# A change to a kernel

A Trainium2 kernel in raw Bass. Each change is traced through the code before it is run; then its result is given, and at the end why.

## The inputs

From the reference program:

~~~python
D_MODEL = 1024
BATCH = 1
SEQ = 256
DEPTH = 2
N_MIXERS = 2
N_MLSTM = (DEPTH + 1) // 2
N_HGRN = DEPTH // 2
CHUNK = 64
M_HEADS = 8
M_DV = D_MODEL // M_HEADS
M_DQK = M_DV // 2
M_QK = M_HEADS * M_DQK
M_V = M_HEADS * M_DV
M_PROJ = 2 * M_QK + 2 * M_V + 2 * M_HEADS
CONV_K = 4
IGATE_CAP = 15.0
HG_EXPAND = 128
HG_HEADS = D_MODEL // HG_EXPAND
HG_DK = HG_EXPAND
HG_DV = D_MODEL // HG_HEADS
HG_PROJ = 2 * HG_HEADS * HG_DK + 2 * D_MODEL
D_FF = 2816
N_EXPERTS = 8
TOP_K = 2
D_FF_EXPERT = D_FF // 2
EPS = 1e-6
NEG = -1e30
F_FLOOR = 1e-30
DEPTH_2 = 1
MEM_LEN = 256
MOBA_HEADS = 8
MOBA_HEAD_DIM = 64
MOBA_BLOCK = 256
MOBA_TOPK = 3
FOX_HEADS = 8
FOX_HEAD_DIM = 64
MEM_HEADS = 4
MEM_HEAD_DIM = 128
Q_BLOCK = 128
ROPE_THETA = 500000.0
ROPE_FRACTION_DIV = 4
N_BRANCHES = 3
D_FF_2 = ((-((-8 * D_MODEL) // 3)) + 255) // 256 * 256
NORM_EPS = 1e-6
MOBA_WIDTH = MOBA_HEADS * MOBA_HEAD_DIM
FOX_WIDTH = FOX_HEADS * FOX_HEAD_DIM
MEM_WIDTH = MEM_HEADS * MEM_HEAD_DIM
def setup_inputs(seed=0):
    out = dict(first_inputs(seed))
    for name, value in second_inputs(seed + 1).items():
        if name != "x":
            out[name + "_2"] = value
    return out
def setup_inputs(seed=0):
    import zlib
    import numpy as np
    out = dict(_drawn_inputs(seed))
    spreads = {}
    factors = {'norm1_w': 3.685,
     'norm2_w': 2.859,
     'm_i_bias': 8.0,
     'm_conv_b': 8.0,
     'm_norm_w': 6.537,
     'h_norm_w': 4.588,
     'g_q_moba_2': 4.199,
     'g_k_moba_2': 5.651,
     'g_q_fox_2': 4.697,
     'g_k_fox_2': 4.615,
     'g_q_mem_2': 8.0,
     'g_k_mem_2': 8.0,
     'g_mem_2': 5.847,
     'b_forget_2': 32.272}
    for name, (base, spread) in spreads.items():
        noise = np.random.default_rng([zlib.crc32(name.encode()), seed]).standard_normal(out[name].shape)
        drawn = base * np.exp(spread * noise) if base else spread * noise
        out[name] = jnp.asarray(drawn.astype(out[name].dtype))
    for name, factor in factors.items():
        out[name] = (out[name] * factor).astype(out[name].dtype)
    return out
~~~

## The kernel

This version passes the check below. Parts that the changes do not touch are left out, as marked.

~~~python
from contextlib import ExitStack
import numpy as np
import concourse.bass as bass
from concourse import mybir
SEQ, D = 256, 1024
KT = D // 128
TT = SEQ // 128
M_HEADS, M_DQK, M_DV = 8, 64, 128
M_QK, M_V = M_HEADS * M_DQK, M_HEADS * M_DV
H_HEADS, H_D = 8, 128
D_FF, N_EXPERTS = 2816, 8
D_GROUP = D_FF // 2
FT = D_GROUP // 128
CONV_K = 4
EPS = 1e-6
F_FLOOR = 1e-30
# ... lines 17 to 22 stand in the diff
V_NORM1, V_NORM2, V_C, V_CONVW, V_CONVB, V_MNORM, V_LB, V_HNORM, V_GMIX, V_GMEM, V_GFFN = \
    0, 16, 32, 40, 72, 80, 88, 96, 104, 112, 120
C_ID, C_CAUSAL, C_CAUSALT, C_COS, C_SIN, C_FOX, C_RANK, C_LEVEL = 0, 128, 256, 384, 400, 416, 434, 448
C_PICK = C_LEVEL + (LEVELS + 1) * 128
C_COLS = C_PICK + 8
BRANCHES = ((0, A_HEADS, A_D, True, False), (A_HEADS, A_HEADS, A_D, True, True),
            (2 * A_HEADS, C_HEADS, C_D, False, False))
QKV_ORDER = (0, 1, 3, 4, 6, 2, 5)
NORMED = ((0, 0, A_D, 0, 0), (1, A_D, A_D, 0, 1), (3, 2 * A_D, A_D, 1, 0), (4, 3 * A_D, A_D, 1, 1),
          (6, 4 * A_D, C_D, 2, 0), (None, 4 * A_D + C_D, C_D, 2, 1))
N_NORMED = len(NORMED)
PAIR_HEADS = 2 + 2 + 1 + 2 + 2 + 1 + 2 + 1
PAIR_FFN = PAIR_HEADS + 2 + 1 + 2 + 2
PAIR_LEVELS = PAIR_FFN + 16 + 2 + 2
PAIR_MOE = PAIR_LEVELS + 2 + 2 + 1 + 2 + 1 + 2
E_PAIRS = 16
HALF_PAIRS = 16
E_GU = ((1, 2, 5), (12, 13, 16))
E_TP = ((3, 6, 6), (14, 18, 18))
E_DOWN = ((7, 9), (19, 21))
E_BACK = ((8, 10), (20, 23))
E_GATHER = (17, 22)
E_PAIRS_2 = 24
PAIR_QKV = PAIR_MOE + E_PAIRS * N_EXPERTS + 2 + 2
PAIR_ATT = PAIR_QKV + 7 + 1 + 6
PAIR_FFN2 = PAIR_ATT + 12 + 2 + 2 + 2
HEAD_OF = tuple((b, h) for b, (_, n, _, _, _) in enumerate(BRANCHES) for h in range(n))
N_HEADS = len(HEAD_OF)
OUT_OF = tuple(4 * b + (h * BRANCHES[b][2]) // 128 for b, h in HEAD_OF)
OUT_LAST = {max(g for g in range(N_HEADS) if OUT_OF[g] == n): n for n in range(12)}
def gate_units(b):
    return tuple(("g", b, c, k0) for c in range(2) for k0 in (0, 4))
def branch_units(b):
    return tuple(("b", b, c, 0) for c in range(2))
ATT_UNITS = (gate_units(0) + gate_units(1) + gate_units(2)
             + branch_units(0) + branch_units(1) + branch_units(2))
N_PAIRS = N_HEADS // 2
ATT_UNITS_IN = ((0, 1),) + tuple((u,) for u in range(2, 12))
ATT_INSIDE = 12
assert len(ATT_UNITS_IN) == N_PAIRS + 1 and len(ATT_UNITS) == ATT_INSIDE + 6
def att_bank(u):
    return 6 if u < ATT_INSIDE else (0, 2, 6)[(u - ATT_INSIDE) % 3]
FEATURE_TPS = (2, 4, 6, 8, 10, 12, 20, 22)
QK_TPS = FEATURE_TPS[-2] - 7
FEATURE_PAIRS = (2, PAIR_HEADS + 1, PAIR_FFN - 1, PAIR_LEVELS - 1,
                 PAIR_MOE - 7, PAIR_MOE + E_PAIRS * N_EXPERTS + 2 + 1,
                 PAIR_FFN2 - 5, PAIR_FFN2 - 1)
M_BEFORE = "wwaawwwwwwawawaa"
M_SLOTS = ("a", "aw", "a", "aw", "a", "aw", "w", "", "")
M_HALVES = ((0, 1), (2,), (3,), (4,), (5,), (6,), (7,), ())
M_STREAM = M_BEFORE + "".join(M_SLOTS)
assert M_STREAM.count("a") == 12 and M_STREAM.count("w") == 14
def m_bank_s(h):
    return 2 * (h % 2)
def m_bank_o(h):
    return 4 + h % 2
# ... lines 79 to 82 left out
H_PLAN = {(1, 1): ((0, "g"), (0, "r")), (2, 1): ((0, "c"),), (4, 1): ((0, 0),), (5, 0): ((0, 1),), (5, 1): ((0, 2),), (6, 0): ((0, 3),), (6, 1): ((0, 4),),
          (7, 0): ((0, 5),), (7, 1): ((0, 6),), (8, 0): ((0, 7),), (8, 1): ((1, 0),), (9, 0): ((0, 8), (1, 1)),
          (9, 1): ((1, 2),), (10, 0): ((1, 3), (0, "o")), (10, 1): ((1, 4),), (11, 0): ((1, 5),), (11, 1): ((1, 6),),
          (12, 0): ((1, 7),), (12, 1): ((1, 8),), (13, 1): ((1, "o"),), (14, 1): ((0, "t"),), (16, 1): ((1, "t"),),
          (17, 1): ((1, "g"), (1, "r")), (18, 1): ((1, "c"),)}
H_STEPS = tuple(step for at in sorted(H_PLAN) for step in H_PLAN[at])
H_ADA = (2, 3, 4, 15)
FFN_ADA = (0, 2, 4, 6, 8, 12, 14, 16)
LATE_ADA = (3, 7, 10, 13)
GATE_ADA = (3, 5, 7, 9)
H_UPDATES = tuple(step for step in H_STEPS if step[1] in range(1, 9))
assert len(LATE_ADA) + len(H_ADA) == len(FFN_ADA) == 8
def h_unit_bank(j):
    return 2 * ((PAIR_LEVELS + j % 2) % 4)
def h_step_bank(n):
    return 2 * ((PAIR_LEVELS + 2 + n % 2) % 4)
def shape_constants():
    c = np.zeros((128, C_COLS), np.float32)
    c[:, C_ID:C_ID + 128] = np.eye(128)
    row, col = np.arange(128)[:, None], np.arange(128)[None, :]
    c[:, C_CAUSAL:C_CAUSAL + 128] = np.where(col > row, -BIG, 0.0)
    c[:, C_CAUSALT:C_CAUSALT + 128] = np.where(row > col, BIG, 0.0)
    rot = A_D // 4
    half = rot // 2
    inv = (1.0 / (np.float32(500000.0) ** (np.arange(half, dtype=np.float32) * np.float32(2.0) / np.float32(rot))))
    ang = np.arange(SEQ, dtype=np.float32)[:, None] * inv.astype(np.float32)[None, :]
    for i in range(TT):
        c[:, C_COS + half * i:C_COS + half * (i + 1)] = np.cos(ang[128 * i:128 * (i + 1)])
        c[:, C_SIN + half * i:C_SIN + half * (i + 1)] = np.sin(ang[128 * i:128 * (i + 1)])
    for h in range(A_HEADS):
        for r in (h, 64 + h):
            c[r, C_FOX] = -8.0
            c[32 + r, C_FOX + 1] = 1.0
            c[32 + r, C_FOX + 2 + h] = 8.0
            c[r, C_FOX + 10 + h] = 1.0
    c[:, C_RANK:C_RANK + 8] = 8 - np.arange(8)
    for lev in range(LEVELS):
        b = 64 >> lev
        ok = (row // (2 * b) == col // (2 * b)) & (row % (2 * b) < b) & (col % (2 * b) >= b)
        c[:, C_LEVEL + 128 * lev:C_LEVEL + 128 * (lev + 1)] = ok
    c[:, C_LEVEL + 128 * LEVELS:C_PICK] = row == col
    c[:, C_PICK:C_PICK + 8] = row % 32 == np.arange(8)[None, :]
    return c
def build(nc, t, out):
    fp, fr, bf, i32 = mybir.dt.float32, mybir.dt.float32r, mybir.dt.bfloat16, mybir.dt.int32
    ALU, ACT, AX = mybir.AluOpType, mybir.ActivationFunctionType, mybir.AxisListType
    ctx = ExitStack()
    with ctx:
        ctx.enter_context(nc.allow_non_contiguous_dma(reason="small parameters"))
        def sb(name, shape, dt=fp):
            return ctx.enter_context(nc.sbuf_tensor(name, shape, dt))
        def sem(name):
            return ctx.enter_context(nc.semaphore(name))
        raw = sb("raw", [128, N_RAW, UNIT])
        whi = sb("whi", [128, N_HL, UNIT], fr)
        wlo = sb("wlo", [128, N_HL, UNIT], fr)
# ... lines 139 to 146 stand in the diff
        ones = sb("ones", [128, SEQ])
        identb = sb("identb", [128, 128], bf)
        maskb = sb("maskb", [128, 2, 128], bf)
        uptob = sb("uptob", [128, 128], bf)
        onesb = sb("onesb", [128, 128], bf)
        choiceb = sb("choiceb", [128, TT, 8], bf)
        vec = sb("vec", [128, 128])
        adab = sb("adab", [128, 96])
        mod = sb("mod", [128, 4, KT])
        cond = sb("cond", [128, KT])
        wsm = sb("wsm", [128, KT, 88])
        gains = sb("gains", [128, 4 * A_D + 2 * C_D])
        col = sb("col", [128, 304])
        crowded = sb("crowded", [128, 1], i32)
        with ExitStack() as plain:
# ... lines 162 to 171 stand in the diff
        nmx, rsum = col[:, 32:40], col[:, 40:48]
        gcol = col[:, 48:64].rearrange("p (i h) -> p i h", i=TT)
        ecol = col[:, 64:80].rearrange("p (i h) -> p i h", i=TT)
        dcol = col[:, 80:96]
        gates = col[:, 96:112].rearrange("p (i e) -> p i e", i=TT)
        bias8 = col[:, 114:118]
        lbc = col[:, 120:136]
        lgt = col[:, 136:152].rearrange("p (i e) -> p i e", i=TT)
        oh = col[:, 152:184].rearrange("p (w i e) -> p w i e", w=2, i=TT)
        lg2 = col[:, 184:200].rearrange("p (i e) -> p i e", i=TT)
        io8 = col[:, 200:208]
        mm2 = col[:, 208:224].rearrange("p (w i) -> p w i", w=8)
        scl = col[:, 224:232]
        slot_of = col[:, 272:292].rearrange("p (i e) -> p i e", i=TT)
        slot_cur = col[:, 292:296].rearrange("p (i x) -> p i x", i=TT)
        gate_cur = col[:, 296:300].rearrange("p (i x) -> p i x", i=TT)
        crowd_f = col[:, 300:301]
        idle_col = col[:, 301:302]
        ms, nt = col[:, 240:256], col[:, 256:272]
        raw_full = [sem(f"raw_full{i}") for i in range(N_RAW_E)]
        first_full = [sem(f"first_full{i}") for i in range(KT - 2)]
        first_copy, first_tp = sem("first_copy"), sem("first_tp")
        w_hi, w_lo = sem("w_hi"), sem("w_lo")
        w_used = sem("w_used")
        ada_used = sem("ada_used")
        sums_in_rows, rows_copied = sem("sums_in_rows"), sem("rows_copied")
        ada_sum, gate_in, late_gate = sem("ada_sum"), sem("gate_in"), sem("late_gate")
        ps_free = sem("ps_free")
        gate_low, up_low, gate_set = sem("gate_low"), sem("up_low"), sem("gate_set")
        silu_done, hid_done = sem("silu_done"), sem("hid_done")
        rows_in, small_in, cst_in, x_in, late_in = (sem("rows_in"), sem("small_in"), sem("cst_in"), sem("x_in"),
                                                    sem("late_in"))
        columns_in, columns_set = sem("columns_in"), sem("columns_set")
        vec_step, act_step = sem("vec_step"), sem("act_step")
        c_in, c_tp, late_small = sem("c_in"), sem("c_tp"), sem("late_small")
        cleared, ones_set, consts_set = sem("cleared"), sem("ones_set"), sem("consts_set")
        rows_t, vec_set, cond_set = sem("rows_t"), sem("vec_set"), sem("cond_set")
        x_ready, x_part, tile_used, f_high = sem("x_ready"), sem("x_part"), sem("tile_used"), sem("f_high")
        sq_done = sem("sq_done")
        ts_ready, tp_done, a_ready = sem("ts_ready"), sem("tp_done"), sem("a_ready")
        small_mm = sem("small_mm")
        g_vec, g_act = sem("g_vec"), sem("g_act")
        conv_done, ogs_set, qk_silu = sem("conv_done"), sem("ogs_set"), sem("qk_silu")
        v_set = sem("v_set")
        col_tp, cols_set = sem("col_tp"), sem("cols_set")
        m_sc, m_exp, m_pt, m_o, heads_done = (sem("m_sc"), sem("m_exp"), sem("m_pt"), sem("m_o"), sem("heads_done"))
        h_act, h_vec, f_set, u_free = sem("h_act"), sem("h_vec"), sem("f_set"), sem("u_free")
        l_kq, l_mm, l_free = sem("l_kq"), sem("l_mm"), [sem("l_free0"), sem("l_free1")]
        n_ts, n_high, h_ready = sem("n_ts"), sem("n_high"), sem("h_ready")
        mem_in, sum_clear, fox_w_set = sem("mem_in"), sem("sum_clear"), sem("fox_w_set")
        half_set, hn_half, mod_set = sem("half_set"), sem("hn_half"), sem("mod_set")
        dve_first, act_first = sem("dve_first"), sem("act_first")
        head_out = sem("head_out")
        tile_low, kv_in = sem("tile_low"), sem("kv_in")
        at_clear = sem("at_clear")
        tokens_set, crowd_set = sem("tokens_set"), sem("crowd_set")
        pick_set, place_tp, place_set = sem("pick_set"), sem("place_tp"), sem("place_set")
        e_gather, e_high, e_in = sem("e_gather"), sem("e_high"), sem("e_in")
        e_silu, e_prod, e_tp, e_hidden = sem("e_silu"), sem("e_prod"), sem("e_tp"), sem("e_hidden")
        e_set, e_low, e_back = sem("e_set"), sem("e_low"), sem("e_back")
        e_hh, t_split, t_back = sem("e_hh"), sem("t_split"), sem("t_back")
        parts_set = sem("parts_set")
        fcum_set, qk_ready, qk_set = sem("fcum_set"), sem("qk_ready"), sem("qk_set")
        fox_set = sem("fox_set")
        t_s, t_max, t_exp, t_p, t_tp, t_pt, t_o, t_y = (sem("t_s"), sem("t_max"), sem("t_exp"), sem("t_p"),
                                                        sem("t_tp"), sem("t_pt"), sem("t_o"), sem("t_y"))
        g_tanh = sem("g_tanh")
        root_in, root_out = sem("root_in"), sem("root_out")
        out_ready, out_done = sem("out_ready"), sem("out_done")
        def tok(ap):
            return ap.rearrange("p (i n) -> p i n", i=TT)
        qk = Z[:, 0:2048].rearrange("p (k t) -> p k t", k=KT)
        vx = Z[:, 2048:2048 + TT * M_HEADS * 129].rearrange("p (i h e) -> p i h e", i=TT, h=M_HEADS)
        og = tok(Z[:, 4352:6400])
        em = Z[:, 6400:7168].rearrange("p (b n) -> p b n", b=2)
        pt = Z[:, 7168:7936].rearrange("p (b n) -> p b n", b=2)
        rows = Z[0:8, 7936:7936 + 8 * SEQ].rearrange("p (r t) -> p r t", r=8)
        high_row = Z[64:72, 7936 + 6 * SEQ:7936 + 7 * SEQ]
        hv = tok(Z[:, 2048:4096])
        at = Z[:, 6400:8448].rearrange("p (g n) -> p g n", g=16)
        ax = Z[:, 8448:9472].rearrange("p (h n) -> p h n", h=H_HEADS)
        flatA = AF[:, :, :].rearrange("p k t -> p (k t)")
        flatT = TS[:, :, :].rearrange("p i n -> p (i n)")
        hq, hk, hb = acc[:, 0, :], acc[:, 1, :], acc[:, 2, :]
        def h_decay(j, c):
            if j == 0:
                return flatA[:, 1024 * c:1024 * c + 1024]
            n = 1024 >> j
            base = 2048 - (4096 >> j)
            return hb[:, base + c * n:base + (c + 1) * n]
        Y = tok(Z[:, 0:2048])
        sil = Z[:, 2048:3072].rearrange("p (b n) -> p b n", b=2)
        hid = Z[:, 3072:4096].rearrange("p (b n) -> p b n", b=2)
        fwb = GB[:, 0, :]
        late_sums = Z[:, 0:2048]
        e_hid = acc[:, 1, :].rearrange("p (b j n) -> p b j n", b=2, j=TT)
        e_out_h, e_out_l = tok(z_back[:, 0:2048]), tok(z_back[:, 2048:4096])
        chosen, place = tok(z_back[:, 4096:4608]), tok(z_back[:, 4608:5120])
# ... lines 270 to 275 stand in the diff
        raw_ffn = raw_at[0:N_RAW] + [Z[:, 4096 + UNIT * i:4096 + UNIT * (i + 1)] for i in range(3)]
        qkv = Z[:, 0:7168].rearrange("p (j i n) -> p j i n", j=7, i=TT)
        mkv = Z[:, 7168:9216].rearrange("p (j i n) -> p j i n", j=2, i=TT)
        prb = Z[:, 9216:10240].rearrange("p (b n) -> p b n", b=2)
        pts = GB[:, 0, :].rearrange("p (b n) -> p b n", b=2)
        fox_w_high, fox_w_low = (a[:, 0:2, :].rearrange("p k t -> p (k t)")[:, 0:40 * KT]
                                 .rearrange("p (k n) -> p k n", k=KT) for a in (HH, HL))
        gate_at = [[qkv[:, 0], qkv[:, 1]], [qkv[:, 3], qkv[:, 4]], [qkv[:, 6], mkv[:, 0]]]
        fox_l = t_high[:, :, :].rearrange("p i n -> p (i n)").rearrange("p (h t) -> p h t", h=A_HEADS)
        fox_r = t_low[:, 0, 512:768]
        fcum_high = t_low[:, 0, 768:1024]
        fcum = TS[:, 1, 768:1024]
        frow = TS[0:40, 1, :].rearrange("p (r t) -> p r t", r=4)
        def wview(w):
            return w.rearrange("(k p) n -> p k n", p=128)
        ada_w = [t["ada_w"][l].rearrange("(k p) n -> k p n", p=128) for l in range(2)]
        m_in, m_out = wview(t["m_w_in"][0]), wview(t["m_w_out"][0])
        h_in, h_out = wview(t["h_w_in"][0]), wview(t["h_w_out"][0])
        w_in2, w_mkv, w_out2 = wview(t["w_in_2"][0]), wview(t["w_mem_kv_2"][0]), wview(t["w_out_2"][0])
        w_br = [wview(t[n][0]) for n in ("w_br_moba_2", "w_br_fox_2", "w_br_mem_2")]
        M_GATES = 2 * M_QK + 2 * M_V
        F_LOGIT = 6 * 512
        Q_MEM = F_LOGIT + A_HEADS
# ... lines 299 to 306 stand in the diff
                self.free_at = {}
            def next_raw(self):
                s = self.slot
                self.slot = (s + 1) % self.depth
                self.uses[s] = self.uses[s] + 1
                return s, self.uses[s] * 16
            def deeper(self):
                assert self.slot == 0
                self.depth, self.at = N_RAW_E, raw_ffn
            def shallow(self):
                assert self.slot < N_RAW
                self.depth, self.at = N_RAW, raw_at
            def next_unit(self):
                u, h = self.unit, self.hl
                self.unit, self.hl = u + 1, (h + 1) % N_HL
                return u, h
            def next_pair(self):
                p, b = self.pair, self.pb
                self.pair, self.pb = p + 1, (b + 1) % 4
# ... lines 326 to 332 stand in the diff
                w.free_at = {(w.slot + k) % w.depth: (w_lo, w.unit - w.depth + k + 1) for k in range(w.depth)}
                return w
        COLS = [(256 * c, min(256, D_GROUP - 256 * c)) for c in range(6)]
        KS = [(4 * g, min(4, FT - 4 * g)) for g in range(3)]
        JOBS = [KT * COLS[j // 2][1] for j in range(12)] + [512 * KS[j % 3][1] for j in range(6)]
        E_COLS = [(512 * c, min(512, D_GROUP - 512 * c)) for c in range(3)]
        E_JOBS = [4 * E_COLS[j // 4][1] for j in range(12)] + JOBS[12:]
        LEAD = 2
        def at_least(eng, s, v):
            if not isinstance(v, int) or v > 0:
                eng.wait_ge(s, v)
        block = ctx.enter_context(nc.Block())
        @block.sync
        def _(sp):
            w = Walk()
            def load(w, src, n, view):
                slot, _ = w.next_raw()
                if slot in w.free_at:
                    s, v = w.free_at[slot]
                    sp.wait_ge(s, v)
                sp.dma_start(view(w.at[slot][:, 0:n]), src).then_inc(raw_full[slot], 16)
                return slot
            def t_unit(w, wm, c0, n):
                slot = load(w, wm[:, 0:KT, c0:c0 + n], KT * n, lambda r: r.rearrange("p (k n) -> p k n", k=KT))
                u, _ = w.next_unit()
                w.free_at[slot] = (w_lo, u + 1)
            def m_unit(w, wm, k0, nk, c0, n=512):
                slot = load(w, wm[:, k0:k0 + nk, c0:c0 + n], nk * n, lambda r: r.rearrange("p (k n) -> p k n", k=nk))
                u, _ = w.next_unit()
                w.free_at[slot] = (w_lo, u + 1)
            def ada_unit(w, layer, chunk, k):
                slot = load(w, ada_w[layer][k, :, chunk * UNIT:(chunk + 1) * UNIT], UNIT, lambda r: r)
                w.ada += 1
                w.free_at[slot] = (ada_used, w.ada)
            def ada_two(w, layer, c0, m):
                src = ada_w[layer][2 * m:2 * m + 2, :, c0:c0 + D].rearrange("k p n -> p k n")
                slot = load(w, src, UNIT, lambda r: r.rearrange("p (k n) -> p k n", k=2))
                w.ada += 1
                w.free_at[slot] = (ada_used, w.ada)
            def m_matrix(w, wm, c0, chunks, kts=KT):
                for c in range(chunks):
                    for k0 in range(0, kts, 4):
                        m_unit(w, wm, k0, 4, c0 + 512 * c)
            def group(w, wg, wu, wd, side=lambda j: None):
                for c, (c0, n) in enumerate(COLS):
                    t_unit(w, wg, c0, n)
                    side(2 * c)
                    t_unit(w, wu, c0, n)
                    side(2 * c + 1)
                for c in range(2):
                    for n, (k0, nk) in enumerate(KS):
                        m_unit(w, wd, k0, nk, 512 * c)
                        side(12 + 3 * c + n)
            def expert(w, e, j0, j1, later=0):
                cut = slice(e, e + 1) if isinstance(e, int) else bass.ds(e, 1)
                wg, wu, wd = (wview(t[n][0][later:][cut].rearrange("o k n -> (o k) n"))
                              for n in ("moe_w_gate", "moe_w_up", "moe_w_down"))
                units = [(wm, k0, 4, c0, n) for c0, n in E_COLS for wm in (wg, wu) for k0 in (0, 4)]
                units += [(wd, k0, nk, 512 * c, 512) for c in range(2) for k0, nk in KS]
                for wm, k0, nk, c0, n in units[j0:j1]:
                    m_unit(w, wm, k0, nk, c0, n)
            def half(w, names, e, side=lambda j: None):
                g, u, d = (t[n][0] for n in names)
                cut = slice(e * D_GROUP, (e + 1) * D_GROUP) if isinstance(e, int) else bass.ds(e * D_GROUP, D_GROUP)
                group(w, wview(g[:, cut]), wview(u[:, cut]), wview(d[cut, :]), side)
            units = [lambda c=c: t_unit(w, m_in, 256 * c, 256) for c in range(4)]
            units += [lambda m=m: m_unit(w, m_in, 4 * (m % 2), 4, 2 * M_QK + 512 * (m // 2)) for m in range(8)]
            units += [lambda m=m: m_unit(w, m_out, 4 * (m // 2), 4, 512 * (m % 2)) for m in range(4)]
            for n in range(KT):
                c0 = D * (n // 2 % 2) + 512 * (n // 4)
                src = ada_w[0][4 * (n % 2):4 * (n % 2) + 4, :, c0:c0 + 512].rearrange("k p n -> p k n")
                if n < 2:
                    slot = load(w, src, UNIT, lambda r: r.rearrange("p (k n) -> p k n", k=4))
                    w.free_at[slot] = (ada_used, n + 1)
                else:
                    sp.dma_start(first_at[n - 2].rearrange("p (k n) -> p k n", k=4), src)\
# ... lines 409 to 414 stand in the diff
                if kind == "a" and w.ada < 16:
                    ada_unit(w, 0, 1, w.ada - 8)
                elif kind == "a":
                    ada_two(w, 0, 4 * D, w.ada - 16)
                else:
                    units[taken]()
                    taken += 1
            for unit in units[taken:]:
                unit()
            def ffn_ada(e, j):
                if j in FFN_ADA:
                    ada_unit(w, 1, e, FFN_ADA.index(j))
                if e == 0 and j in GATE_ADA:
                    ada_two(w, 0, 5 * D, GATE_ADA.index(j))
                if e == 1 and j in LATE_ADA:
                    ada_unit(w, 1, 2, LATE_ADA.index(j))
            w.deeper()
            for slot in range(N_RAW, N_RAW_E):
                w.free_at[slot] = (ts_ready, 4)
            for e in range(2):
                half(w, ("ffn_w_gate", "ffn_w_up", "ffn_w_down"), e, lambda j: ffn_ada(e, j))
            w.shallow()
            units = [lambda c=c: t_unit(w, h_in, 256 * c, 256) for c in (4, 5, 0, 1, 6, 7, 2, 3)]
            units += [lambda m=m: m_unit(w, h_in, 4 * (m % 2), 4, 2 * D + 512 * (m // 2)) for m in range(8)]
            units += [lambda m=m: m_unit(w, h_out, 4 * (m // 2), 4, 512 * (m % 2)) for m in range(4)]
            for u, unit in enumerate(units):
                unit()
                if u in H_ADA:
                    ada_unit(w, 1, 2, len(LATE_ADA) + H_ADA.index(u))
            w.depth = N_RAW_E
            assert w.slot == 0
            expert(w, 0, 0, N_RAW)
            sp.wait_ge(heads_done, 2)
            expert(w, 0, N_RAW, N_RAW_E)
            with sp.Fori(0, N_EXPERTS - 1) as e:
                v = w.after_groups(e)
                sp.compute_val(e * (D * D_GROUP) * 4)
                expert(v, e, N_RAW_E, 18)
                expert(v, e, 0, N_RAW_E, 1)
            w = w.after_groups(N_EXPERTS - 1)
            expert(w, N_EXPERTS - 1, N_RAW_E, 18)
            w.depth = N_RAW
            m_matrix(w, w_mkv, 0, 2)
            for blk in QKV_ORDER:
                m_matrix(w, w_in2, Q_MEM if blk == 6 else 512 * blk, 1)
            for kind, b, c, k0 in ATT_UNITS:
                if kind == "g":
                    m_unit(w, w_in2, k0, 4, A_COL + D * b + 512 * c)
                else:
                    m_unit(w, w_br[b], 0, 4, 512 * c)
            m_matrix(w, w_out2, 0, 2)
            with sp.Fori(0, 2) as e:
                half(w.after_groups(e), ("w_gate_2", "w_up_2", "w_down_2"), e)
            out_rows = out[0].rearrange("(i p) n -> p i n", p=128)
            sp.wait_ge(out_ready, 1)
            sp.dma_start(out_rows[:, :, 0:512], X[:, :, 0:512]).then_inc(out_done, 16)
            for i in range(TT):
                sp.wait_ge(out_ready, i + 2)
                sp.dma_start(out_rows[:, i, 512:D], X[:, i, 512:D]).then_inc(out_done, 16)
            sp.wait_ge(out_done, 48)
        @block.gpsimd
        def _(pool):
            pool.memset(ones[:, :], 1.0).then_inc(ones_set, 1)
            pool.wait_ge(columns_in, 16)
            pool.tensor_copy(wsm[:, :, 32:40], wsm[:, :, 8:16]).then_inc(columns_set, 1)
            pool.wait_ge(l_mm, 2)
            pool.memset(at, 0.0).then_inc(at_clear, 1)
            pool.wait_ge(l_mm, len(H_STEPS))
            pool.memset(Y, 0.0).then_inc(sum_clear, 1)
        @block.scalar
        def _(act):
            steps = [0]
            def link(ins):
                steps[0] += 1
                ins.then_inc(act_step, 1)
                act.wait_ge(act_step, steps[0])
            act.dma_start(cst[:, C_ID:C_ID + 128], t["shape_consts"][:, C_ID:C_ID + 128]).then_inc(cst_in, 16)
# ... lines 492 to 505 left out
            def hi(w, n=UNIT):
# ... lines 507 to 510 left out
                act.activation(whi[:, h, 0:n], w.at[s][:, 0:n], ACT.Copy).then_inc(w_hi, 1)
# ... lines 512 to 593 left out
            def group(w, side=lambda j: None, begin=0):
                first_unit, first_pb, done = w.unit - begin, w.pb, w.hidden
# ... lines 596 to 608 left out
            def group_halves(w, n_done):
                first_unit, first_pair, done = w.unit - LEAD, w.pb, 6 * n_done + 12
# ... lines 611 to 656 left out
            def expert(v, e, tiles, last=False):
                first = v.unit - LEAD
                banks = [2 * ((v.pb + i) % 4) for i in range(E_PAIRS)]
# ... lines 660 to 669 left out
                def hidden_high(c):
                    act.wait_ge(e_tp, 3 * e + c + 1)
                    nb = E_COLS[c][1] // 128
                    act.activation(HH[:, 4 * c:4 * c + nb, 0:128 * tiles], features_of(banks[(5, 8, 11)[c]], nb, tiles),
# ... lines 674 to 676 left out
                for j in range(LEAD, 18 + LEAD):
# ... lines 678 to 690 left out
                    if j == 14:
                        v.pb = (v.pb + 9) % 4
# ... lines 693 to 698 left out
            def two_experts(v, e, last=False):
                first = v.unit - LEAD
                banks = [2 * ((v.pb + i) % 4) for i in range(E_PAIRS_2)]
# ... lines 702 to 709 left out
                def hidden_high(x, c):
# ... lines 711 to 713 left out
                    act.activation(HH[:, 4 * c:4 * c + nb, 128 * x:128 * x + 128], src, ACT.Copy).then_inc(e_hh, 1)
# ... lines 715 to 860 left out
            w.pair, w.pb = PAIR_FFN, PAIR_FFN % 4
# ... lines 862 to 923 left out
            def level_out(c, s):
# ... lines 925 to 935 left out
                for r in range(0, 128, 2 * b):
                    ins = act.activation(at[r:r + b, g0:g0 + 8, r + b:r + 2 * b], src[r:r + b, :, r + b:r + 2 * b], ACT.Copy)
# ... lines 938 to 951 left out
            def normed_high(c):
# ... lines 953 to 955 left out
                for k in range(4):
                    kk = 4 * c + k
                    act.activation(HH[:, kk, :], ps[:, bank + k // 2, SEQ * (k % 2):SEQ * (k % 2) + SEQ], ACT.Identity,
# ... lines 959 to 1001 left out
            w.depth = N_RAW_E
# ... lines 1003 to 1016 left out
            w.pair, w.pb = PAIR_MOE - 3, (PAIR_MOE - 3) % 4
# ... lines 1018 to 1032 left out
            w.depth = N_RAW
# ... lines 1034 to 1134 left out
            w.pair, w.pb = PAIR_FFN2, PAIR_FFN2 % 4
# ... lines 1136 to 1139 left out
        def _(pe):
# ... lines 1141 to 1234 left out
            def keep_busy(w, n, bank=None):
                if bank is None:
                    at_least(pe, ps_free, w.pair - 3)
                    bank = 2 * w.pb
# ... lines 1239 to 1269 left out
            def group(w, between=lambda: None, halves=False, begin=False, after_first=lambda: None):
# ... lines 1271 to 1288 left out
                for c in range(2):
                    bank = pair(w)
                    for k0, nk in KS:
                        if c == 0:
                            pe.wait_ge(hid_done, done + min(6, (k0 + nk + 1) // 2))
                        m_unit(w, bank, k0, nk, FT, HH, HL, by_tile=c == 1 and k0 == KS[-1][0])
# ... lines 1295 to 1315 left out
            def expert(w, e, tiles, last=False):
# ... lines 1317 to 1325 left out
                for i in range(TT):
                    for j in range(tiles):
                        ins = pe.transpose(ps[:, bank, SEQ * j + 128 * i:SEQ * j + 128 * (i + 1)],
                                           chosen[:, i, 128 * j:128 * (j + 1)].bitcast(fp), ident)
# ... lines 1330 to 1356 left out
                for k0, nk in KS:
                    pe.wait_ge(e_hidden, 3 * e + 1 + k0 // 4)
                    m_unit(w, bank, k0, nk, FT, HH, HL, tiles=tiles)
# ... lines 1360 to 1362 left out
                for k0, nk in KS:
# ... lines 1364 to 1366 left out
                    m_unit(w, bank, k0, nk, FT, HH, HL, tiles=tiles)
                put_back(pair(w), 1)
            def two_experts(w, e, last=False):
# ... lines 1370 to 1383 left out
                for i in range(TT):
                    for x in range(2):
                        ins = pe.transpose(ps[:, bank, SEQ * x + 128 * i:SEQ * x + 128 * (i + 1)],
                                           chosen[:, i, 128 * x:128 * (x + 1)].bitcast(fp), ident)
                ins.then_inc(place_tp, 1)
                for x in range(2):
# ... lines 1390 to 1414 left out
                    for k0, nk in KS:
                        pe.wait_ge(e_hidden, 6 * e + 3 * x + 1 + k0 // 4)
                        m_unit(w, bank, k0, nk, FT, HH, HL, tiles=1, t0=x)
# ... lines 1418 to 1420 left out
                    for k0, nk in KS:
# ... lines 1422 to 1427 left out
                        m_unit(w, bank, k0, nk, FT, HH, HL, tiles=1, t0=x)
# ... lines 1429 to 1440 left out
            def first_ada(n):
                f, a, m = n // 4, n // 2 % 2, n % 2
                if n < 2:
                    pe.wait_ge(raw_full[n], 16)
                    unit = raw_at[n]
# ... lines 1446 to 1454 left out
                ins.then_inc(ada_used, 1)
# ... lines 1456 to 1530 left out
            def m_gate_half(n):
# ... lines 1532 to 1539 left out
                else:
                    u, h_ = w.unit - 1, (w.hl - 1) % N_HL
# ... lines 1542 to 1553 left out
            for slot in range(M_HEADS + 1):
# ... lines 1555 to 1560 left out
                if slot == M_HEADS - 1:
                    p, _ = w.next_pair()
                    pe.wait_ge(ps_free, p)
                    pe.wait_ge(ada_used, 16)
# ... lines 1565 to 1591 left out
            pe.wait_ge(ada_used, 20)
# ... lines 1593 to 1601 left out
            def second_gate():
                pe.wait_ge(ada_used, 29)
                ada_rows(pair(w), acc[:, 2, :], 1024).then_inc(ada_sum, 1)
            group(w, second_gate, begin=True)
            pe.wait_ge(ada_used, 32)
# ... lines 1607 to 1638 left out
            def value_product(c):
# ... lines 1640 to 1645 left out
                for i in range(TT):
                    for h in range(4 * c, 4 * c + 4):
                        o = ps[:, bank + i, 128 * (h % 4):128 * (h % 4) + 128]
                        ins = pe.matmul(o, at[:, 2 * h + i, :], hv[:, i, 128 * h:128 * h + 128], start=True, stop=i == 0)
# ... lines 1650 to 1662 left out
            def gate_sums(c):
                n = H_STEPS.index((c, "g"))
                pe.wait_ge(l_free[n % 2], n // 2)
                pe.wait_ge(ada_used, 44 + 4 * c)
                sums, n0 = ((acc[:, 1, :], 0), (late_sums, 1024))[c]
                ada_rows(h_step_bank(n), sums, n0).then_inc(l_mm, 1)
            def row_sums(c):
                n = H_STEPS.index((c, "r"))
                pe.wait_ge(l_free[n % 2], n // 2)
                pe.wait_ge(ada_used, 44 + 4 * c)
# ... lines 1673 to 1708 left out
            for k0 in (0, 4):
                pe.wait_ge(h_ready, 1 + k0 // 4)
                for c in range(2):
                    if k0 == 0:
                        pe.wait_ge(u_free, 7 + c)
                    m_unit(w, out_banks[c], k0, 4, KT, HH, HL, by_tile=c == 1 and k0 == 4)
# ... lines 1715 to 1892 left out
            def stream_half(u, i):
# ... lines 1894 to 1904 left out
                sh, sl, s0, kts = (AH, AL, k0, KT) if kind == "g" else (HH, HL, 4 * b, 4)
# ... lines 1906 to 1948 left out
            assert w.pair == PAIR_FFN2 and w.pb == PAIR_FFN2 % 4
# ... lines 1950 to 1952 left out
        def _(dve):
# ... lines 1954 to 1967 left out
            def bank_of(w):
                return 2 * w.pb
            def lo(w, n=UNIT):
# ... lines 1971 to 1973 left out
                dve.tensor_tensor(wlo[:, h, 0:n], w.at[s][:, 0:n], whi[:, h, 0:n].bitcast(fp), ALU.subtract)\
# ... lines 1975 to 1978 left out
            def ada_unit(w, sums, k):
                s, full = w.next_raw()
                at_least(dve, ada_used, w.ada)
                dve.wait_ge(raw_full[s], full)
                if k == 0:
                    ins = dve.tensor_scalar(sums, w.at[s], cond[:, 0:1], None, ALU.mult)
                else:
                    ins = dve.scalar_tensor_tensor(sums, w.at[s], cond[:, k:k + 1], sums, ALU.mult, ALU.add)
                ins.then_inc(ada_used, 1)
                w.ada += 1
            def ada_two(w, sums, m):
                s, full = w.next_raw()
                at_least(dve, ada_used, w.ada)
                dve.wait_ge(raw_full[s], full)
                two = w.at[s].rearrange("p (k n) -> p k n", k=2)
# ... lines 1994 to 1997 left out
                dve.scalar_tensor_tensor(sums, two[:, 1, :], cond[:, 2 * m + 1:2 * m + 2], sums, ALU.mult, ALU.add)\
                   .then_inc(ada_used, 1)
                w.ada += 1
# ... lines 2001 to 2039 left out
            def features_low(w, scale, qs=(0, 1), frees=(1, 1)):
                for q in qs:
                    counts["tp"] += 1
                    bank = bank_of(w)
                    for k in range(4):
                        kk = 4 * q + k
                        dve.wait_ge(f_high, counts["high"] + 2 * (k // 2) + 2)
                        ins = dve.scalar_tensor_tensor(AL[:, kk, :], ps[:, bank + k // 2, SEQ * (k % 2):SEQ * (k % 2) + SEQ],
                                                       scale if isinstance(scale, float) else scale[:, kk:kk + 1],
                                                       AH[:, kk, :].bitcast(fp), ALU.mult, ALU.subtract)
# ... lines 2050 to 2059 left out
            def to_features(w, scale, shift=None, split=True):
                for q in range(2):
                    counts["tp"] += 1
                    if q:
# ... lines 2064 to 2069 left out
                        if split:
                            dve.tensor_tensor(AL[:, 4:8, :], AF[:, 4:8, :], AH[:, 4:8, :].bitcast(fp), ALU.subtract)\
# ... lines 2072 to 2089 left out
                    dve.tensor_tensor(AL[:, half_, :], AF[:, half_, :], AH[:, half_, :].bitcast(fp), ALU.subtract)\
# ... lines 2091 to 2096 left out
            def first_parts(w, scale, shift=None):
# ... lines 2098 to 2100 left out
                for q in range(2):
                    counts["tp"] += 1
                    dve.wait_ge(tp_done, FEATURE_TPS[stage] - 1 + q)
                    bank = 2 * ((w.pb + q) % 4)
# ... lines 2105 to 2112 left out
            def low_parts(w, scale):
                dve.wait_ge(dve_first, counts["first"])
                for q in range(2):
                    bank = bank_of(w)
                    for k in range(4 * q, 4 * q + 4):
                        if k % 4 == 2:
                            dve.wait_ge(act_first, counts["first"] - 2 + 2 * q)
                        ins = dve.scalar_tensor_tensor(AL[:, k, :], ps[:, bank + k % 4 // 2, SEQ * (k % 2):SEQ * (k % 2) + SEQ],
                                                       scale[:, k:k + 1], AH[:, k, :].bitcast(fp), ALU.mult, ALU.subtract)
# ... lines 2122 to 2126 left out
            def shifted_low_parts(w, scale, shift):
                for q in range(2):
                    bank = 2 * ((w.pb + q) % 4)
# ... lines 2130 to 2134 left out
                for q in range(2):
# ... lines 2136 to 2140 left out
                    dve.tensor_tensor(AL[:, half_, :], AF[:, half_, :], AH[:, half_, :].bitcast(fp), ALU.subtract)\
# ... lines 2142 to 2196 left out
            def evac_t(w, c, done):
# ... lines 2198 to 2201 left out
                hh = HH[:, 2 * c:2 * c + n // SEQ, :].rearrange("p k t -> p (k t)")
                hl = HL[:, 2 * c:2 * c + n // SEQ, :].rearrange("p k t -> p (k t)")
                link(dve.tensor_copy(hh, hid[:, c % 2, 0:n]))
                dve.tensor_tensor(hl, hid[:, c % 2, 0:n], hh.bitcast(fp), ALU.subtract).then_inc(hid_done, 1)
# ... lines 2206 to 2216 left out
            def evac_halves(w, c, done):
# ... lines 2218 to 2221 left out
                hh = HH[:, 2 * c:2 * c + n // SEQ, :].rearrange("p k t -> p (k t)")
                hl = HL[:, 2 * c:2 * c + n // SEQ, :].rearrange("p k t -> p (k t)")
                link(dve.tensor_tensor(hid[:, c % 2, 0:n], sil[:, c % 2, 0:n], hid[:, c % 2, 0:n], ALU.mult))
                link(dve.tensor_copy(hh, hid[:, c % 2, 0:n]))
                dve.tensor_tensor(hl, hid[:, c % 2, 0:n], hh.bitcast(fp), ALU.subtract).then_inc(hid_done, 1)
# ... lines 2227 to 2275 left out
            w.ada = KT
# ... lines 2277 to 2282 left out
            def first_rows_out(f):
                dve.wait_ge(ada_used, 4 * f + 4)
# ... lines 2285 to 2292 left out
            def first_features(k0, n, bank, at=0):
# ... lines 2294 to 2298 left out
                return dve.tensor_tensor(AL[:, k0:k0 + n, :], AF[:, k0:k0 + n, :], AH[:, k0:k0 + n, :].bitcast(fp), ALU.subtract)
# ... lines 2300 to 2315 left out
            dve.tensor_tensor(AL[:, 6:8, :], AF[:, 6:8, :], AH[:, 6:8, :].bitcast(fp), ALU.subtract).then_inc(a_ready, 1)
# ... lines 2317 to 2320 left out
            def take(order):
                for kind in order:
                    if kind == "a" and w.ada < 16:
                        ada_unit(w, acc[:, 1, :], w.ada - 8)
                    elif kind == "a":
                        ada_two(w, acc[:, 2, 0:D], w.ada - 16)
# ... lines 2327 to 2510 left out
            def level_mask(c, s):
# ... lines 2512 to 2519 left out
                for r in (0, 64):
                    rc = slice(r, r + 64)
                    mask = cst[rc, c0 + r:c0 + r + 64].bitcast(i32).rearrange("p (o n) -> p o n", o=1).to_broadcast([64, 8, 64])
                    ins = dve.copy_predicated(at[rc, 8 * c:8 * c + 8, rc], mask, src[rc, :, rc])
# ... lines 2524 to 2544 left out
            def normed_low(c):
                n = H_STEPS.index((c, "t"))
                bank = h_step_bank(n)
                for k in range(4):
                    kk = 4 * c + k
                    dve.wait_ge(n_high, 4 * c + 2 * (k // 2) + 2)
                    ins = dve.scalar_tensor_tensor(HL[:, kk, :], ps[:, bank + k // 2, SEQ * (k % 2):SEQ * (k % 2) + SEQ],
                                                   vec[:, V_HNORM + kk:V_HNORM + kk + 1], HH[:, kk, :].bitcast(fp),
# ... lines 2553 to 2635 left out
            w.depth = N_RAW_E
# ... lines 2637 to 2648 left out
            for q in range(2):
                counts["tp"] += 1
                dve.wait_ge(tp_done, FEATURE_TPS[stage] - 1 + q)
                for k in (4 * q, 4 * q + 1):
                    dve.tensor_scalar(AF[:, k, :], ps[:, 2 * ((w.pb + q) % 4), SEQ * (k % 2):SEQ * (k % 2) + SEQ],
# ... lines 2654 to 2679 left out
            def tokens_low(i, bank):
                dve.wait_ge(t_split, i + 1)
                return dve.tensor_tensor(t_low[:, i, :].rearrange("p (b n) -> p b n", b=2), ps[:, bank:bank + 2, :],
                                         t_high[:, i, :].bitcast(fp).rearrange("p (b n) -> p b n", b=2), ALU.subtract)
# ... lines 2684 to 2715 left out
            def memory_norm(j, at=(12, 13)):
# ... lines 2717 to 2729 left out
                if j in at:
                    q = at.index(j)
# ... lines 2732 to 2736 left out
            def memory_low(bank, q):
                for k in range(4):
                    kk = 4 * q + k
                    ins = dve.scalar_tensor_tensor(AL[:, kk, :], ps[:, bank + k // 2, SEQ * (k % 2):SEQ * (k % 2) + SEQ],
                                                   vec[:, V_GMEM + kk:V_GMEM + kk + 1], AH[:, kk, :].bitcast(fp),
# ... lines 2742 to 2747 left out
            def expert_low(v, n, tiles, last=False):
                for q in range(2):
# ... lines 2750 to 2753 left out
                    else:
                        dve.tensor_tensor(low, features_of(bank_of(v), 4, tiles), high.bitcast(fp), ALU.subtract).then_inc(e_in, 1)
# ... lines 2756 to 2761 left out
            def expert(v, e, tiles, last=False):
# ... lines 2763 to 2774 left out
                def split(c):
                    dve.wait_ge(e_hh, 3 * e + c + 1)
                    nb = E_COLS[c][1] // 128
                    hh, hl = (a[:, 4 * c:4 * c + nb, 0:128 * tiles] for a in (HH, HL))
                    dve.tensor_tensor(hl, features_of(bank_of(v), nb, tiles), hh.bitcast(fp), ALU.subtract)\
# ... lines 2780 to 2783 left out
                def output_low(c):
# ... lines 2785 to 2787 left out
                    dve.tensor_tensor(e_out_l[:, 0:tiles, cut], ps[:, bank:bank + tiles, :],
                                      e_out_h[:, 0:tiles, cut].bitcast(fp), ALU.subtract).then_inc(e_low, 1)
# ... lines 2790 to 2833 left out
            def two_experts(v, e, last=False):
                first = v.unit - LEAD
                banks = [2 * ((v.pb + i) % 4) for i in range(E_PAIRS_2)]
# ... lines 2837 to 2844 left out
                def split(x, c):
                    dve.wait_ge(e_hh, 6 * e + 3 * x + c + 1)
                    nb = E_COLS[c][1] // 128
                    hh, hl = (a[:, 4 * c:4 * c + nb, 128 * x:128 * x + 128] for a in (HH, HL))
                    src = ps[:, banks[E_TP[x][c]] + c // 2, 0:128 * nb].rearrange("p (k t) -> p k t", k=nb)
                    dve.tensor_tensor(hl, src, hh.bitcast(fp), ALU.subtract).then_inc(e_hidden, 1)
# ... lines 2851 to 2853 left out
                def output_low(x, c):
                    dve.wait_ge(e_set, 4 * e + 2 * x + c + 1)
                    cut = slice(512 * c, 512 * c + 512)
                    dve.tensor_tensor(e_out_l[:, x, cut], ps[:, banks[E_DOWN[x][c]], :], e_out_h[:, x, cut].bitcast(fp),
# ... lines 2858 to 2868 left out
                def next_low(q):
# ... lines 2870 to 2876 left out
                    dve.tensor_tensor(low, features_of(banks[E_GATHER[q]], 4, TT), high.bitcast(fp), ALU.subtract)\
# ... lines 2878 to 2963 left out
            w.depth = N_RAW
# ... lines 2965 to 2987 left out
            dve.tensor_tensor(fox_w_low, wsm[:, :, 48:88], fox_w_high.bitcast(fp), ALU.subtract).then_inc(fox_w_set, 1)
# ... lines 2989 to 2995 left out
            def forget_sums():
# ... lines 2997 to 3001 left out
                for r in (0, 32):
                    ins = dve.tensor_tensor(fcum[64 + r:72 + r, :], fcum[r:r + 8, :], fcum_high[r:r + 8, :].bitcast(fp),
                                            ALU.subtract)
                link(ins)
                link(dve.tensor_copy(fcum[0:40, :], fcum_high[0:40, :].bitcast(fp)))
# ... lines 3007 to 3075 left out
            def split_values(gh):
# ... lines 3077 to 3079 left out
                hh, hl = HH[:, n, :], HL[:, n, :]
                link(dve.tensor_copy(hh, ps[:, bank, 0:SEQ]))
                dve.tensor_tensor(hl, ps[:, bank, 0:SEQ], hh.bitcast(fp), ALU.subtract).then_inc(t_y, 1)
# ... lines 3083 to 3154 left out
~~~

## The check

Each version is built for the chip and then run in the instruction-level simulator with its race detector on. The run must end, and the outputs must be finite and agree with the reference within bounds. A version can fail by a data race, a semaphore race, a deadlock, NaN or inf, wrong values, a read of memory that it has not written, or a refusal by the build. The simulator fills memory that was never written with NaN and refuses most reads of bytes that still belong to an earlier tile.

## Change 1, to the kernel above

~~~diff
--- before.py
+++ after.py
@@ -17,6 +17,7 @@
 BIG = 1e30
 A_HEADS, A_D, C_HEADS, C_D = 8, 64, 4, 128
 N_RAW, N_HL = 3, 3
+N_RAW_M = 5
 N_RAW_E = 6
 UNIT = 2048
 LEVELS = 7
@@ -139,8 +140,6 @@
         X = sb("X", [128, TT, D])
         AHL = sb("AHL", [128, KT, 2, SEQ], fr)
         AH, AL = AHL[:, :, 0, :], AHL[:, :, 1, :]
-        HH = sb("HH", [128, 12, SEQ], fr)
-        HL = sb("HL", [128, 12, SEQ], fr)
         acc = sb("acc", [128, 3, UNIT])
         GB = sb("GB", [128, 2, D])
         cst = sb("cst", [128, C_COLS])
@@ -162,10 +161,14 @@
             AF = plain.enter_context(nc.sbuf_tensor("AF", [128, KT, SEQ], fp))
             TS = plain.enter_context(nc.sbuf_tensor("TS", [128, TT, D], fp))
             Z = plain.enter_context(nc.sbuf_tensor("Z", [128, 10240], fp))
+            HF = plain.enter_context(nc.sbuf_tensor("HF", [128, 12, SEQ], fp))
+            LF = plain.enter_context(nc.sbuf_tensor("LF", [128, 12, SEQ], fp))
         t_high = sb("t_high", [128, TT, D], fr)
         t_low = sb("t_low", [128, TT, D], fr)
         sb("z_front", [128, 5120])
         z_back = sb("z_back", [128, 5120], fr)
+        HH = sb("HH", [128, 12, SEQ], fr)
+        HL = sb("HL", [128, 12, SEQ], fr)
         ident = cst[:, C_ID:C_ID + 128]
         ps = ctx.enter_context(nc.psum_tensor("ps", [128, 8, 512], fp))
         ss, rs = col[:, 0:16], col[:, 16:32]
@@ -270,6 +273,7 @@
         numbers = Z[:, 4096:4352]
         logit_parts = Z[:, 4352:4608]
         raw_at = [raw[:, i, :] for i in range(N_RAW)] + [acc[:, 0, :], acc[:, 2, :], Z[:, 2048:4096]]
+        raw_mlstm = raw_at[0:N_RAW + 1] + [LF[:, 4:12, :].rearrange("p k t -> p (k t)")]
         first_at = [acc[:, 0, :], acc[:, 1, :], acc[:, 2, :], Z[:, 0:2048], Z[:, 4352:6400], Z[:, 6400:8448]]
         first_rows = Z[:, 8448:8960]
         FIRST_BANK = 6
@@ -299,8 +303,8 @@
         A_COL = Q_MEM + 512
         class Walk:
             def __init__(self):
-                self.slot, self.depth, self.uses = 0, N_RAW, [0] * N_RAW_E
-                self.at = raw_at
+                self.slot, self.depth, self.uses = 0, N_RAW_M, [0] * N_RAW_E
+                self.at = raw_mlstm
                 self.unit, self.hl = 0, 0
                 self.pair, self.pb = 0, 0
                 self.ada = self.hidden = 0
@@ -326,7 +330,7 @@
                 return p, 2 * b
             def after_groups(self, n, pairs=8, hidden=0):
                 w = Walk()
-                w.slot, w.hl, w.pb, w.ada, w.depth = self.slot, self.hl, self.pb, self.ada, self.depth
+                w.slot, w.hl, w.pb, w.ada, w.depth, w.at = self.slot, self.hl, self.pb, self.ada, self.depth, raw_at
                 w.uses = [c + n * (18 // self.depth) for c in self.uses]
                 w.unit, w.pair = self.unit + n * 18, self.pair + n * pairs
                 w.hidden = self.hidden + n * hidden
@@ -409,6 +413,7 @@
                       .then_inc(first_full[n - 2], 16)
                 if n == 5:
                     units[0]()
+            w.free_at[N_RAW] = (ada_used, 3)
             w.ada = KT
             taken = 1
             for kind in M_STREAM[1:]:
~~~

### Trace

1. The diff, hunk by hunk.
 - `N_RAW_M = 5` is a new constant.
 - `HH` and `HL` leave their place before `acc`.
 - `HF` and `LF` ([128,12,256] fp32) join the `plain` stack; `HH` and `HL` are allocated after `z_back`.
 - `raw_mlstm` is slots 0..2 of `raw`, then `acc[:,0,:]`, then `LF[:,4:12,:]`.
 - `Walk` starts with depth 5 and `at = raw_mlstm`.
 - `after_groups` sets `w.at = raw_at`.
 - The sync stream gains `w.free_at[N_RAW] = (ada_used, 3)`.

2. Do the aliases line up? In floats per partition, `AF` 2048, `TS` 2048, `Z` 10240, `HF` 3072 and `LF` 3072 are freed together. Then `t_high` 2048, `t_low` 2048, `z_front`+`z_back` 10240, `HH` 3072 and `HL` 3072 take the same run. `LF` lies exactly on `HL`, and the total is unchanged. `LF[:,4:12,:]` is 8·256 = 2048 = `UNIT` contiguous floats, legal as a DMA target and as an fp32 operand of ScalarE or VectorE.

3. Slot arithmetic. Loads 0 and 1 are the first ada blocks, in slots 0 and 1; `units[0]()` is load 2 in slot 2. `M_STREAM[j]` is load j+2: load 3 (w) slot 3, load 4 (a) slot 4, load 5 (a) slot 0, load 6 (w) slot 1. The total is 2 + 16 units + 12 ada = 30, and 30 mod 5 = 0, so `deeper()`'s `assert self.slot == 0` holds, as 30 mod 3 did. Each of the five slots has 6 uses by then; slot 5 has 0. The FFN makes 36+16+4+4 = 60 loads, 60 mod 6 = 0, so `shallow()` passes at slot 0. HGRN makes 20+4 = 24, again slot 0 for `assert w.slot == 0`.

4. Do the semaphore counts follow? Every walker takes `self.uses[s] * 16` from the same class, so slot 3's first FFN load is use 7 and its consumer waits for 112. `after_groups` adds 18//depth to each use, independent of the start. The initial offsets on ScalarE and VectorE are in left-out lines; a start at slot 2 is the same under either depth.

5. Slot 3, first trip. `first_at[0]` is also `acc[:,0,:]`, filled for n=2 and read by TensorE. Does load 3 overwrite it early? `w.free_at[N_RAW] = (ada_used, 3)` makes sync wait for three `first_ada` increments. VectorE's ada units start from `w.ada = KT`, and `at_least(dve, ada_used, w.ada)` holds them behind 8, so the value 3 can come only from TensorE, whose matmuls complete in order. That n=2 is among its first three calls rests on the call order, not printed. All eight first DMAs are issued before this wait, so no cycle arises.

6. Slot 3, later trips: loads 8, 13, 18, 23, 28, each behind the previous use's `w_lo` or `ada_used`. Who else touches `acc[:,0,:]` then? The printed mLSTM sums go to `acc[:,1,:]` and `acc[:,2,0:D]`; `hq` is HGRN, later. The convolution's lines are left out.

7. Slot 4: loads 4, 9, 14, 19, 24, 29, in bytes of `HL[:,4:12]`. Load 4 has no wait and is the first printed access there. Load 29 is the last `m_out` unit; it waits for `ada_used` 19 and may land while heads run. Would head outputs be written into `HL[:,4:8]`? `FEATURE_PAIRS[1]` is `PAIR_HEADS + 1`, and `features_low` with `qs` halves writes `AL[:, kk, :]`; this points to `AH`/`AL` for the mLSTM output. The printed writes of `HL` are the FFN's `evac_t`, `normed_low` and later stages. The FFN reaches `HL[:,4:]` at c=2, after the mLSTM output was formed from load 29's unit.

8. Change of buffer at `deeper()`. Slots 3 and 4 move to `Z` with `free_at = (ts_ready, 4)`, which replaces the old entries. Could use 7's increment mix with use 6's? The printed stages suggest that `ts_ready` 4 belongs to the norm after the mLSTM output, which needs units 14 and 15 consumed; its increment is not printed. Slots 0..2 keep entries from loads 25..27, the right predecessors.

9. Does any walker keep a stale `at`? The FFN sets `raw_ffn` and `shallow()` restores `raw_at`; `after_groups` copies start from the mLSTM list without the new assignment, and `w.at = raw_at` closes that. Depth 6 after HGRN indexes `raw_at`, which has six entries.

10. Weighing: no printed line gives a fault. The riskiest new access is the DMA into `LF[:,4:12]` during the heads; `AL[:, kk, :]` as target of `features_low` closes it as far as printed. The remaining risk is an unprinted user of `acc[:,0,:]` or `HL` in the mLSTM, which would be a data race. The forecast is a pass.

Verdict before the run: it passes the check (chance of passing: 75 in 100).

### Result

The version failed with a semaphore race.

~~~text
SemaphoreRace: SP (I-121) increments semaphore 103:raw_full3 from 96 to 112 and is not ordered after Activation (I-860)'s wait for it >= 96, which can be met by SP (I-111) (incremented it to 96) and also by this update: on hardware the wait may pass after either.
~~~

## Trying a fix

Step 8 asked this: load 28, SP I-111, takes `raw_full3` to 96, and the first FFN load there, I-121, to 112. `(ts_ready, 4)` replaces `(w_lo, 15)`, losing the order after Activation I-860's wait; slot 4 loses `(w_lo, 16)` alike. Sync must wait for both.

~~~diff
--- before.py
+++ after.py
@@ -435,4 +435,5 @@
                     ada_unit(w, 1, 2, LATE_ADA.index(j))
             w.deeper()
+            sp.wait_ge(w_lo, w.unit)
             for slot in range(N_RAW, N_RAW_E):
                 w.free_at[slot] = (ts_ready, 4)
~~~

At that point `w.unit` is 16, so `w_lo` 16 covers loads 28 and 29, while `ts_ready` still guards `Z`. Both loads are already issued and precede every FFN load in consumption order, so a cycle is unlikely. No space or count changes. The remaining risk is a left-out mLSTM access to `acc[:,0,:]` or `HL` that the first fault hid. Chance of passing: 80 in 100.

The patched version passed the check.

The run confirms that ordering the next loads after the splits of units 14 and 15 answers the race; the patched version was not run on a chip. The patch cures the fault but adds order: its one wait stands before every FFN load, so those in slots 0 to 2, which needed only `ada_used` 20 and `w_lo` 13 and 14, now wait for `w_lo` 16 too. The first run reported nothing about slot 4.

## Why change 1 failed

A slot's semaphore outlives a change of its buffer: a wait on `ts_ready` clears the bytes in `Z`, not the count in `raw_full`. The kernel before the change had the same overwrite, but with depth 3 slots 3 to 5 had no earlier use in the mLSTM.

The old and new loads write different bytes (`acc[:, 0, :]`, then `Z[:, 4096:6144]`), yet a chip could still be harmed, which was not run. The Trainium skill's page on DMA says that completions of two DMAs sharing a semaphore can fill a count before the first has landed, so ScalarE could split stale weights.

The trace in hindsight. Step 8 went wrong. It asked the right question about the replaced entries, then closed it with "The printed stages suggest that `ts_ready` 4 belongs to the norm after the mLSTM output". No printed increment of `ts_ready` supports that. Printed lines point the other way: `FEATURE_TPS`, whose entries are counts of `tp_done`, has 4 as its second entry, and `FEATURE_PAIRS[1]` is `PAIR_HEADS + 1`, which step 7 itself took for the mLSTM output features. Those precede the `m_out` products of units 14 and 15, so a fourth `ts_ready` likely says nothing of units 14 and 15.

Following `m_unit` to the entries that the loop discards, `w_lo` 15 and 16, would have shown the lost edge. Step 10's "no printed line gives a fault" passed over that overwrite: it named only a data race as the remaining risk and dropped the reuse of the semaphore that step 8 had raised. The counts in steps 3 and 7 hold, and the patched version ran without the data race that step 10 feared.

To carry over. When a ring of DMA slots is deepened or moved, check each place that overwrites a slot's free condition: moving the slot to other bytes does not release its semaphore. The next load's increment must still be ordered after the last wait on that semaphore, or after the increments which that wait counts; it races when it is ordered after neither.
